# A change to a kernel

A Trainium2 kernel in raw Bass. Each change is traced through the code before it is run; then its result is given, and at the end why.

## The inputs

From the reference program:

~~~python
D_MODEL = 1024
BATCH = 1
SEQ = 256
DEPTH = 2
GRID_W = 64
HEAD_DIM = 64
N_HEADS_TOTAL = D_MODEL // HEAD_DIM
GROUP_HEADS = N_HEADS_TOTAL // 4
GROUP_KV_HEADS = GROUP_HEADS // 2
GQA_GROUP = GROUP_HEADS // GROUP_KV_HEADS
MIX_WIDTH = 4 * GROUP_HEADS * HEAD_DIM
ROPE_THETA = 10000.0
NORM_EPS = 1e-6
Q_BLOCK = 128
NEG_INF = -1e30
NA_WIN_ROWS = 8
NA_WIN_COLS = 16
MLA_Q_RANK = D_MODEL // 4
MLA_KV_RANK = D_MODEL // 8
MLA_NOPE = HEAD_DIM
MLA_ROPE = HEAD_DIM // 2
MLA_V = HEAD_DIM
SW_WINDOW = 128
D_FF = 2816
CONV_W = 3
SPLIT_SIZES = (
    GROUP_HEADS * HEAD_DIM, GROUP_HEADS * HEAD_DIM, GROUP_HEADS * HEAD_DIM,
    MLA_Q_RANK, MLA_KV_RANK, MLA_ROPE,
    GROUP_HEADS * HEAD_DIM, GROUP_KV_HEADS * HEAD_DIM, GROUP_KV_HEADS * HEAD_DIM,
    GROUP_HEADS * HEAD_DIM, GROUP_KV_HEADS * HEAD_DIM, GROUP_KV_HEADS * HEAD_DIM,
)
IN_COLS = sum(SPLIT_SIZES)
HEAD_DIM_2 = D_MODEL // 16
SB_HEADS = 6
ML_HEADS = 6
SG_GROUPS = 4
IN_WIDTH = sum(IN_SIZES)
def setup_inputs(seed=0):
    out = dict(first_inputs(seed))
    for name, value in second_inputs(seed + 1).items():
        if name != "x":
            out[name + "_2"] = value
    return out
def setup_inputs(seed=0):
    import zlib
    import numpy as np
    out = dict(_drawn_inputs(seed))
    spreads = {}
    factors = {'mla_q_gain': 2.866,
     'ax_q_gain': 3.139,
     'ax_k_gain': 3.065,
     'sw_sink': 8.0,
     'conv_b': 4.167,
     'norm1_g_2': 4.338,
     'sb_qn_g_2': 8.0,
     'sb_kn_g_2': 8.0,
     'ml_conv_b_2': 8.0,
     'ml_i_b_2': 64.0,
     'sg_vn_g_2': 8.0,
     'sg_b_2': 8.0,
     'out_g_2': 5.346,
     'norm2_g_2': 8.0}
    for name, (base, spread) in spreads.items():
        noise = np.random.default_rng([zlib.crc32(name.encode()), seed]).standard_normal(out[name].shape)
        drawn = base * np.exp(spread * noise) if base else spread * noise
        out[name] = jnp.asarray(drawn.astype(out[name].dtype))
    for name, factor in factors.items():
        out[name] = (out[name] * factor).astype(out[name].dtype)
    return out
~~~

## The kernel

This version passes the check below. Parts that the changes do not touch are left out, as marked.

~~~python
from collections import namedtuple
from contextlib import ExitStack
import numpy as np
import concourse.bass as bass
from concourse import mybir
F32 = mybir.dt.float32
F32R = mybir.dt.float32r
BF16 = mybir.dt.bfloat16
U32 = mybir.dt.uint32
ALU = mybir.AluOpType
ACT = mybir.ActivationFunctionType
AX = mybir.AxisListType.X
P = 128
T = 256
NT = T // P
D = 1024
KD = D // P
L = 2
HD = 64
EPS = 1e-6
# ... lines 21 to 28 left out
NF = FF // P
# ... lines 30 to 38 left out
    plan, at = {}, 0
# ... lines 40 to 48 left out
def build(nc, a, out, dbg=None, blocks=(1, 2)):
    with ExitStack() as ctx:
        sb = lambda name, shape, dt=F32: ctx.enter_context(nc.sbuf_tensor(name, shape, dt))
        X = sb("X", [P, NT, D])
        CON = sb("CON", [P, NCONST])
        ZERO = sb("ZERO", [P, 512], BF16)
        STAT = sb("STAT", [P, 192])
        HALF = sb("HALF", [P, 64])
        GAINS = sb("GAINS", [P, 5, L, KD])
        ARENA_N = 45824
        HT_AT = ARENA_N
# ... lines 60 to 62 left out
        bank = [ctx.enter_context(nc.psum_tensor(f"bank{i}", [P, 512], F32)) for i in range(8)]
# ... lines 64 to 67 left out
        def S(name):
            if name not in semaphores:
                semaphores[name] = nc.alloc_semaphore(name, row_loaded[-1].num + 1 + len(semaphores))
                numbers_used.add(semaphores[name].num)
            return semaphores[name]
# ... lines 73 to 85 left out
        ident = const("ident")
        def arena(at, n, parts=P):
# ... lines 88 to 100 left out
        HT_HI = view(parts(HT_AT, KD * T), (T, KD), (1, T))
        HT_LO = view(parts(HT_AT + KD * T, KD * T), (T, KD), (1, T))
        def mm3(out_ap, w_hi, w_lo, x_hi, x_lo, start, stop):
            mm = nc.tensor.matmul
            mm(out_ap, w_hi, x_hi, start=start, stop=False, skip_group_check=True)
            mm(out_ap, w_lo, x_hi, start=False, stop=False, skip_group_check=True)
            return mm(out_ap, w_hi, x_lo, start=False, stop=stop, skip_group_check=True)
# ... lines 108 to 115 left out
        def rope(dve, x1, x2, y1, y2, cos, sin, t1, t2):
# ... lines 117 to 124 left out
            tt(t2, x1, sin, ALU.mult)
            dve.drain()
# ... lines 127 to 221 stand in the diff
                u = parts(unit_at + (n % UNITS) * UNIT_N, UNIT_N)
                w = chunks[n // KD][1]
                return u[:, 0:w], u[:, 512:512 + w]
            def raw(n):
                return arena(raw_at + (n // 2 % PIECES) * PIECE_N + (n % 2) * 512, chunks[n // KD][1])
            def load(sp, q0, q1):
                for q in range(q0, q1):
                    if q >= PIECES:
                        sp.wait_ge(S(tag + "_lo"), 2 * (q - PIECES) + 2)
# ... lines 231 to 235 left out
            def high(act, n):
# ... lines 237 to 239 left out
                if n >= UNITS:
                    act.wait_ge(S(tag + "_used"), n - UNITS + 1)
                nc.scalar.copy(unit(n)[0], raw(n)).then_inc(S(tag + "_hi"), 1)
            def low(dve, n):
                dve.wait_ge(S(tag + "_hi"), n + 1)
                nc.vector.tensor_tensor(unit(n)[1], raw(n), unit(n)[0], ALU.subtract).then_inc(S(tag + "_lo"), 1)
            def highs(act, n0, n1):
                for n in range(n0, n1):
                    high(act, n)
# ... lines 249 to 264 stand in the diff
            up_raw_at, up_at = at + 12288, at + 4096
            down_raw_at, down_at = at, (at + 16384, at + 2048)
# ... lines 267 to 446 left out
            return stage(sp_up_early=sp_up_early, sp_down_early=sp_down_early, sp_rest=sp_rest, pe_early=pe_early, pe=pe, act_early=act_early, act=act,
                         dve_early=dve_early, dve=dve, out_bank=[[bank[2 * t + n] for n in range(2)] for t in range(NT)],
                         done=(s_("down_used"), NF + 2))
        def first_layers():
            RING_AT, UNIT_AT = 0, PIECES * PIECE_N
            MIX_AT = UNIT_AT + UNITS * UNIT_N
# ... lines 453 to 480 left out
            xn = shaped(post_gain_at + 2 * D, NT, D)
# ... lines 482 to 484 left out
            mix_post = arena(post_gain_at, D)
            ffn_post = arena(post_gain_at + D, D)
            FFN_AT = MIX_AT
            junk = shaped(FFN_AT + 18432, 2 * NT, 512)
            in_chunks = [(0, 416), (D_Q, 512), (C_Q, 512), (A_Q, 512), (A_V, 256)]
            out_chunks = [(n, 512) for n in range(0, D, 512)]
            in_linear, out_linear, ring = [], [], [0] * PIECES
            for l in range(L):
                in_linear.append(ring_linear(f"in1_{l}", a["w_in"][l].rearrange("(k p) n -> p k n", p=P), RING_AT, UNIT_AT,
                                             in_chunks, ring))
                ring = [ring[q] + len(range(q, in_linear[l].pieces, PIECES)) for q in range(PIECES)]
# ... lines 496 to 502 stand in the diff
                sp.dma_start(w_ukv, a["mla_w_ukv"][l, :, :]).then_inc(S(f"lat_params_{l}"), 16)
                sp.dma_start(ax_gain, a["ax_gain"][l:l + 1, :].broadcast_to([P, 384])).then_inc(S(f"ax_gain_{l}"), 16)
                sp.dma_start(sink, a["sw_sink"][l:l + 1, :].broadcast_to([P, 4])).then_inc(S(f"sink_loaded_{l}"), 16)
                sp.dma_start(arena(bias_at, 4 * NT * T), a["rpb_rows"][l, :, :]).then_inc(S(f"rpb_loaded_{l}"), 16)
            def mixing(l):
                s_ = lambda name: S(f"{name}_{l}")
                inp, out = in_linear[l], out_linear[l]
                n_chunks, n_units = len(in_chunks), inp.n_units
# ... lines 511 to 514 left out
                t1_at = mixed_at + 768
# ... lines 516 to 522 stand in the diff
                for x in (qb, kb):
# ... lines 524 to 544 left out
                NHD = len(heads)
# ... lines 546 to 556 left out
                def pool(pool):
                    pool.wait_ge(s_("lat_squares"), 1)
                    nc.gpsimd.tensor_scalar(ssB[:, 0:2], ssB[:, 0:2], 1.0 / 256, EPS, ALU.mult, ALU.add)
                    nc.gpsimd.tensor_scalar(ssB[:, 2:4], ssB[:, 2:4], 1.0 / 128, EPS, ALU.mult, ALU.add)
                    pool.drain()
                    nc.gpsimd.tensor_tensor(ssB, ssB, HALF[:, 0:4], ALU.pow).then_inc(s_("lat_rstd"), 1)
                    pool.wait_ge(s_("rpb_loaded"), 16)
                    pool.wait_ge(S("consts1_loaded"), 16)
                    for h in range(4):
                        last = nc.gpsimd.tensor_tensor(bias[:, h, :, :], bias[:, h, :, :], const("mask_na", (T, NT), (1, T)),
                                                       ALU.add)
                    last.then_inc(s_("bias_ready"), 1)
                    pool.wait_ge(s_("ax_sums"), 1)
                    nc.gpsimd.tensor_scalar(ssC[:, :, 0:4], ssC[:, :, 0:4], 1.0, HD * EPS, ALU.mult, ALU.add)
                    nc.gpsimd.tensor_scalar(ssC[:, :, 4:6], ssC[:, :, 4:6], 1.0 / HD, EPS, ALU.mult, ALU.add)
                    pool.drain()
                    nc.gpsimd.tensor_tensor(ssC, ssC, view(HALF[:, 0:12], (6, NT), (1, 6)), ALU.pow).then_inc(s_("ax_rstd"), 1)
                    for h in range(NHD):
                        pool.wait_ge(s_("att_recip"), h + 1)
                        nc.gpsimd.tensor_scalar(p_sb[:, h % 3, 1, :], p_sb[:, h % 3, 1, :], sums[:, h, 1:2], None,
                                                ALU.mult).then_inc(s_("att_probs_pool"), 1)
                def act(act):
                    junk = shaped(mixed_at + 1600, 256)
                    def taken(c):
                        n0, w = in_chunks[c]
                        act.wait_ge(S(f"in1_{l}_used"), KD * (c + 1))
# ... lines 583 to 585 left out
                    def lat_squares():
                        act.drain()
                        for t in range(NT):
                            nc.scalar.activation(junk, z[:, t, B_CQ:B_CQ + 256], ACT.Square, accum_out=ssB[:, t:t + 1])
                            act.drain()
                            last = nc.scalar.activation(junk[:, 0:128], z[:, t, B_CKV:B_CKV + 128], ACT.Square,
                                                        accum_out=ssB[:, 2 + t:3 + t])
# ... lines 593 to 601 left out
                    def lat_turned():
                        act.wait_ge(s_("lat_params"), 48)
                        for i in range(3):
                            act.wait_ge(s_("lat_turned"), i + 1)
                            nc.scalar.mul(latT[:, i, :], bank[i][:, 0:T], mla_gain[:, i:i + 1]).then_inc(s_("latT_ready"), 1)
# ... lines 607 to 630 left out
                    def out_turned(h):
                        act.wait_ge(s_("att_turned"), h + 1)
                        if h >= 2:
                            act.wait_ge(s_("att_values"), h - 1)
                        nc.scalar.copy(pT[:, h % 2, :, :], view(bank[2 + h % 2][:, :], (T, 2), (1, T))
                                       ).then_inc(s_("att_probsT"), 1)
                    def high_part(pair):
                        act.wait_ge(s_("att_values"), 2 * pair + 2)
                        nc.scalar.copy(HT_HI[:, pair, :], bank[4 + pair % 2][:, 0:T]).then_inc(s_("att_hi"), 1)
                    for n in range(UNITS, n_units):
# ... lines 641 to 654 left out
                        if (c, k) == (3, 7):
                            act.drain()
                            nc.scalar.activation(c_in, cqk, ACT.Square).then_inc(s_("ax_squares"), 1)
# ... lines 658 to 665 left out
                    for h in range(NHD):
# ... lines 667 to 669 left out
                        if h + 2 < NHD:
# ... lines 671 to 678 stand in the diff
                        return view(src[:, 0:1, base:base + 1], (stride, NT), (width, heads), (1, w))
# ... lines 680 to 728 left out
                    def scaled(h):
                        kind, i = heads[h][0], heads[h][6]
                        dve.wait_ge(s_("att_scores"), h + 1)
                        s = view(score_bank[h % 3][:, :], (T, NT), (1, T))
                        if masked[h]:
                            if h >= 3:
                                dve.wait_ge(s_("att_exp"), h - 2)
                            if kind == "na":
                                dve.wait_ge(s_("bias_ready"), 1)
                            add = bias[:, i, :, :] if kind == "na" else const("mask_sw", (T, NT), (1, T))
                            nc.vector.scalar_tensor_tensor(s_sb[:, h % 3, :, :], s, HD ** -0.5, add, ALU.mult, ALU.add
                                                           ).then_inc(s_("att_scaled"), 1)
                            s = s_sb[:, h % 3, :, :]
                            dve.drain()
                        last = nc.vector.tensor_reduce(nmax[:, h, :], s, AX, ALU.max, negate=True)
                        if kind == "sw":
                            dve.drain()
                            last = nc.vector.tensor_scalar(nmax[:, h, :], nmax[:, h, :], nsink[:, i:i + 1], None,
                                                           ALU.min)
                        last.then_inc(s_("att_max"), 1)
# ... lines 749 to 791 left out
                    for h in range(NHD):
                        if h + 1 < NHD:
                            normalised(h + 1)
                        if h + 3 < NHD:
                            scaled(h + 3)
                        if h >= 2 and h % 2 == 0:
# ... lines 798 to 805 stand in the diff
                        for i in range(3):
                            for t in range(NT):
                                last = nc.tensor.transpose(bank[i][:, t * P:(t + 1) * P], lat[:, t, i * P:(i + 1) * P], ident)
# ... lines 809 to 836 left out
                    def scores(h):
# ... lines 838 to 846 left out
                        for t in range(NT):
                            tok = slice(t * P, (t + 1) * P)
# ... lines 849 to 851 left out
                        last.then_inc(s_("att_scores"), 1)
                    def turn(h):
                        pe.wait_ge(s_("att_probs"), h + 1)
                        pe.wait_ge(s_("att_probs_pool"), h + 1)
                        if h >= 2:
                            pe.wait_ge(s_("att_probsT"), h - 1)
# ... lines 858 to 862 left out
                    def values(h):
                        pe.wait_ge(s_("att_probsT"), h + 1)
# ... lines 865 to 872 left out
                        last.then_inc(s_("att_values"), 1)
                    def out_bank(c, t):
                        return bank[2 * c + t]
                    def projected(n0, n1):
                        for n in range(n0, n1):
                            if n == 0:
# ... lines 879 to 891 stand in the diff
                        if (c, k) == (1, 4):
# ... lines 893 to 907 left out
                    for h in range(NHD):
                        turn(h)
                        if h + 3 < NHD:
                            scores(h + 3)
                        else:
# ... lines 913 to 931 stand in the diff
                    sp.wait_ge(*mixed.all_scores)
                    sp.dma_start(mix_post, a["mix_post_gain"][l:l + 1, :].broadcast_to([P, D])
                                 ).then_inc(S(f"mix_post_{l}"), 16)
                    up_down.sp_up_early(sp)
                    sp.wait_ge(*mixed.all_values)
                    up_down.sp_down_early(sp)
                    sp.dma_start(ffn_post, a["ffn_post_gain"][l:l + 1, :].broadcast_to([P, D])
                                 ).then_inc(S(f"ffn_post_{l}"), 16)
                    sp.wait_ge(*out.raw_free)
                    if l + 1 < L:
                        following.load(sp, 0, PIECES)
                    up_down.sp_rest(sp)
                    if l + 1 < L:
                        after_ffn.read(sp)
                        following.load(sp, PIECES, PIECES + 4)
# ... lines 947 to 985 stand in the diff
            first = in_linear[0]
            pre = pre_norm("norm", lambda t: (S(f"x_loaded{t}"), 16), 0, 0, xn)
            with nc.Block() as b:
                @b.sync
                def _(sp):
                    for t in range(NT):
                        sp.dma_start(X[:, t, :], a["x"][0, t * P:(t + 1) * P, :]).then_inc(S(f"x_loaded{t}"), 16)
# ... lines 993 to 998 left out
                    first.load(sp, PIECES, first.pieces)
                    for l in range(L):
                        mixings[l].sp(sp)
                        feedings[l].sp(sp)
                @b.gpsimd
# ... lines 1004 to 1016 stand in the diff
                    first.highs(act, 6, UNITS)
                    for l in range(L):
                        mixings[l].act(act)
                        feedings[l].act(act)
# ... lines 1021 to 1027 stand in the diff
                    first.lows(dve, 6, UNITS)
                    for l in range(L):
                        mixings[l].dve(dve)
                        feedings[l].dve(dve)
# ... lines 1032 to 1038 stand in the diff
        def second_layers():
            RING_AT, UNIT_AT = 0, PIECES * PIECE_N
            HEADS_AT, WQ_AT, XN_AT, KEYS_AT, GATES_AT, WORK_AT = 16384, 24576, 32768, 34816, 36864, 38688
            SLOTS_AT = [HEADS_AT + s * 2 * D for s in range(4)] + [s * 2 * D for s in (0, 1, 4, 5, 2, 3, 6, 7)]
            slot = [arena(at, 2 * D) for at in SLOTS_AT]
# ... lines 1044 to 1058 left out
            xn = shaped(XN_AT, NT, D)
# ... lines 1060 to 1092 left out
            def mixing_in(l, ring):
                n_chunks, n_units = len(in_chunks), KD * len(in_chunks)
# ... lines 1095 to 1112 left out
                def out_bank(c, i):
                    return bank[2 * (c % 2) + i]
                def load(sp, q0, q1):
# ... lines 1116 to 1123 left out
                def high(act, n):
# ... lines 1125 to 1130 left out
                def low(dve, n):
                    dve.wait_ge(S("in2_hi"), n + 1)
                    nc.vector.tensor_tensor(unit(n)[1], raw(n), unit(n)[0], ALU.subtract).then_inc(S("in2_lo"), 1)
                def act_take(act, c):
# ... lines 1135 to 1143 left out
                    else:
                        if c == 2:
                            act.wait_ge(S("mix2_params"), N_PARAMS)
                        for i in range(2):
                            f = d0 + i
                            nc.scalar.copy(qkc[:, f, :], out_bank(c, i)[:, 0:T])
                            last = nc.scalar.activation(qkm[:, f, :], out_bank(c, i)[:, 0:T], ACT.Identity,
                                                        scale=conv[:, f, 3:4], bias=conv[:, f, 4:5])
# ... lines 1152 to 1218 left out
                def dve(dve, attend):
# ... lines 1220 to 1229 left out
                    for n in range(UNITS, n_units):
# ... lines 1231 to 1270 left out
                        if (c, k) == (7, 3):
                            dve.drain()
                            tt(row(6), row(4), row(5), ALU.add).then_inc(S("m_ready"), 1)
# ... lines 1274 to 1306 left out
                def pool(pool):
                    nc.gpsimd.memset(vaug, 1.0).then_inc(S("vaug_ones"), 1)
                    pool.wait_ge(S("sb_sums"), 1)
                    nc.gpsimd.tensor_scalar(STAT[:, 0:24], STAT[:, 0:24], EPS, None, ALU.add)
                    pool.drain()
                    nc.gpsimd.tensor_tensor(STAT[:, 0:24], STAT[:, 0:24], HALF[:, 0:24], ALU.pow
                                            ).then_inc(S("sb_rstd"), 1)
                    pool.wait_ge(S("mix2_params"), N_PARAMS)
                    nc.gpsimd.tensor_tensor(sgw, sgw, const("tril_t", (0, SGG), (1, P)), ALU.mult).then_inc(S("sgw_ready"), 1)
                    pool.wait_ge(S("sgv_sums"), 1)
                    nc.gpsimd.tensor_scalar(STAT[:, 32:40], STAT[:, 32:40], 1.0 / HD, EPS, ALU.mult, ALU.add)
                    pool.drain()
                    nc.gpsimd.tensor_tensor(STAT[:, 32:40], STAT[:, 32:40], HALF[:, 0:8], ALU.pow
                                            ).then_inc(S("sgv_rstd"), 1)
                def pe(pe, attend):
# ... lines 1322 to 1343 left out
                        last.then_inc(S("cols_turned"), 1)
                    for n in range(n_units):
# ... lines 1346 to 1352 stand in the diff
                        hi, lo = unit(n)
                        for i in range(2):
                            part = slice(i * P, (i + 1) * P)
                            if kind == "rows":
                                last = mm3(out_bank(c, i)[:, 0:w], HT_HI[:, k, part], HT_LO[:, k, part], hi, lo,
# ... lines 1358 to 1406 left out
            HT = [shaped(HT_AT + t * 2 * D, KD, P) for t in range(NT)]
# ... lines 1408 to 1437 left out
            def mixing_out(l, ring, next_loads):
                w_view = a["w_out_2"][l].rearrange("(k p) n -> p k n", p=P)
                def gain(k):
                    return GAINS[:, 4, l, k:k + 1]
# ... lines 1442 to 1464 left out
                def used(x, j):
                    t, heads = groups[j]
                    return x[:, 0:(t + 1) * len(heads) * P]
# ... lines 1468 to 1470 left out
                def scaled(dve, j):
                    t, heads = groups[j]
                    if j == 0:
                        dve.wait_ge(S("consts2_loaded"), 16)
                    dve.wait_ge(S("sb_scores"), j + 1)
                    if t == 1:
                        first = lambda x: view(x, (2 * P, len(heads)), (1, P))
                        nc.vector.tensor_scalar(first(zs[j]), first(sb_bank[j]), HD ** -0.5, None, ALU.mult)
                    nc.vector.scalar_tensor_tensor(last_blocks(zs[j], j), last_blocks(sb_bank[j], j), HD ** -0.5,
                                                   const("strict_big", (0, len(heads)), (1, P)), ALU.mult, ALU.subtract
                                                   ).then_inc(S("sb_scaled"), 1)
# ... lines 1482 to 1634 left out
                def pool(pool):
                    def y_root(t):
                        pool.wait_ge(S("y_sums"), t + 1)
                        pool_rstd(pool, ss16[t], 1.0 / HD, 16).then_inc(S("y_rstd"), 1)
                    def x_root(t):
                        pool.wait_ge(S("x_sums"), t + 1)
                        nc.gpsimd.tensor_tensor(x_rstd[:, t:t + 1], xss[:, 2 * t:2 * t + 1], HALF[:, 0:1], ALU.pow
                                                ).then_inc(S("x_rstd"), 1)
                    y_root(0)
                    x_root(0)
                    y_root(1)
                    for i, (t, c) in enumerate(rows):
                        if i == 0:
                            pool.wait_ge(S("sb_values"), N_GROUPS)
                            pool.wait_ge(S("ml_values"), N_GROUPS)
                        if i == 4:
                            pool.wait_ge(S("out2_done"), 2 * NT - 1)
                        if i == 8:
                            pool.wait_ge(S("out2_done"), 2 * NT)
                        if i % TOPK == 0:
                            pool.wait_ge(S("picked_ready"), i // TOPK + 1)
                        if i >= SLOTS:
                            pool.wait_ge(S("row_used"), i - SLOTS + 1)
                        nc.gpsimd.indirect_dma_start(
                            out=slot[i % SLOTS], out_offset=None, in_=table[:, :],
                            in_offset=bass.IndirectOffsetOnAxis(ap=picked[:, t, c:c + 1], axis=0)
                        ).then_inc(row_loaded[i % SLOTS], 16)
                        if i == SLOTS + SUM_ROW - 3:
                            x_root(1)
# ... lines 1664 to 2087 left out
            for l in range(L):
                first = mixing_in(l, ring)
                ring = [ring[q] + len(range(q, first.pieces, PIECES)) for q in range(PIECES)]
# ... lines 2091 to 2097 stand in the diff
                        if l == 0:
                            first.load(sp, 0, PIECES)
                        load_params(sp, l)
                        first.load(sp, PIECES, first.pieces)
# ... lines 2102 to 2126 stand in the diff
                    b.gpsimd(rest_of.pool)
                    b.scalar(rest_of.act)
# ... lines 2129 to 2140 left out
        with nc.Block() as b:
            @b.sync
            def _(sp):
                sp.dma_start(out[0].rearrange("(t p) d -> p t d", p=P), X[:, :, :]).then_inc(S("stored"), 16)
                sp.wait_ge(S("stored"), 16)
def constants():
# ... lines 2147 to 2153 left out
    tok = (np.arange(2)[None, :] * P + p[:, None])
# ... lines 2155 to 2162 left out
    before = p[:, None] < p
# ... lines 2164 to 2179 left out
def lay_out(i):
    f = {k: np.asarray(v) for k, v in i.items()}
    cols = lambda g: np.ascontiguousarray(g.reshape(L, -1, P).transpose(0, 2, 1))
# ... lines 2183 to 2188 left out
    for at in (1696, 1184):
# ... lines 2190 to 2235 left out
~~~

## The check

Each version is built for the chip and then run in the instruction-level simulator with its race detector on. The run must end, and the outputs must be finite and agree with the reference within bounds. A version can fail by a data race, a semaphore race, a deadlock, NaN or inf, wrong values, a read of memory that it has not written, or a refusal by the build. The simulator fills memory that was never written with NaN and refuses most reads of bytes that still belong to an earlier tile.

## Change 1, to the kernel above

~~~diff
--- before.py
+++ after.py
@@ -127,95 +127,98 @@
             return tt(y2, t1, t2, ALU.add)
         def stage(**programs):
             return namedtuple("Stage", programs)(**programs)
-        def keep_busy(count):
+        def keep_busy(count, to=bank[7]):
             for _ in range(count):
-                nc.tensor.matmul(bank[7][:, :], ZERO[:, 0:P], ZERO[:, :], start=True, stop=True)
-        def post_norm(turn, done, out_bank, gain, gain_sem, mg, junk):
+                nc.tensor.matmul(to[:, :], ZERO[:, 0:P], ZERO[:, :], start=True, stop=True)
+        def post_norm(turn, done, out_bank, gain, gain_sem, mg, junk, by_half=False):
             tag = "post"
             before, before_x = 2 * NT * turn, NT * turn
             ss, rstd = STAT[:, 112:116], STAT[:, 116:118]
-            def act(act):
-                act.wait_ge(*done)
-                for t in range(NT):
-                    for n in range(2):
-                        if n == 1:
-                            act.wait_ge(S(tag + "_scaled"), before + 2 * t + 1)
-                        nc.scalar.activation(junk[:, 2 * t + n, :], out_bank[t][n][:, :], ACT.Square, scale=D ** -0.5,
-                                             accum_out=ss[:, 2 * t + n:2 * t + n + 1]).then_inc(S(tag + "_squares"), 1)
-            def pool(pool):
-                for t in range(NT):
-                    pool.wait_ge(S(tag + "_squares"), before + 2 * t + 2)
-                    nc.gpsimd.tensor_scalar(rstd[:, t:t + 1], ss[:, 2 * t:2 * t + 1], ss[:, 2 * t + 1:2 * t + 2], EPS,
-                                            ALU.add, ALU.add)
-                    pool.drain()
-                    nc.gpsimd.tensor_tensor(rstd[:, t:t + 1], rstd[:, t:t + 1], HALF[:, 0:1], ALU.pow
-                                            ).then_inc(S(tag + "_rstd"), 1)
-            def dve(dve):
-                dve.wait_ge(*done)
+            order = [(t, n) for n in range(2) for t in range(NT)] if by_half else [(t, n) for t in range(NT) for n in range(2)]
+            squares_of = [order.index((t, 1)) + 1 for t in range(NT)]
+            def act(act, i):
+                t, n = order[i]
+                act.wait_ge(*done(t, n))
+                if n == 1 and not by_half:
+                    act.wait_ge(S(tag + "_scaled"), before + 2 * t + 1)
+                nc.scalar.activation(junk[:, 2 * t + n, :], out_bank[t][n][:, :], ACT.Square, scale=D ** -0.5,
+                                     accum_out=ss[:, 2 * t + n:2 * t + n + 1]).then_inc(S(tag + "_squares"), 1)
+            def pool(pool, t):
+                pool.wait_ge(S(tag + "_squares"), before + squares_of[t])
+                nc.gpsimd.tensor_scalar(rstd[:, t:t + 1], ss[:, 2 * t:2 * t + 1], ss[:, 2 * t + 1:2 * t + 2], EPS,
+                                        ALU.add, ALU.add)
+                pool.drain()
+                nc.gpsimd.tensor_tensor(rstd[:, t:t + 1], rstd[:, t:t + 1], HALF[:, 0:1], ALU.pow
+                                        ).then_inc(S(tag + "_rstd"), 1)
+            def scaled(dve, t, n):
+                if turn_waits(t, n):
+                    dve.wait_ge(*turn_waits(t, n))
+                cols = slice(n * 512, (n + 1) * 512)
+                nc.vector.tensor_tensor(mg[:, t, cols], out_bank[t][n][:, :], gain[:, cols], ALU.mult
+                                        ).then_inc(S(tag + "_scaled"), 1)
+            def turn_waits(t, n):
+                if by_half:
+                    return S(tag + "_squares"), before + order.index((t, n)) + 1
+                return (S(tag + "_squares"), before + 2 * t + 1) if n == 0 else done(t, n)
+            def dve_scaled(dve):
                 dve.wait_ge(S(gain_sem), 16)
-                for t in range(NT):
-                    for n in (1, 0):
-                        if n == 0:
-                            dve.wait_ge(S(tag + "_squares"), before + 2 * t + 1)
-                        cols = slice(n * 512, (n + 1) * 512)
-                        nc.vector.tensor_tensor(mg[:, t, cols], out_bank[t][n][:, :], gain[:, cols], ALU.mult
-                                                ).then_inc(S(tag + "_scaled"), 1)
+                for t, n in ([(0, 0), (1, 0), (0, 1)] if by_half else [(0, 1), (0, 0), (1, 1), (1, 0)]):
+                    scaled(dve, t, n)
+            def dve_x(dve, t):
+                if by_half and t == 1:
+                    scaled(dve, 1, 1)
                 dve.drain()
-                for t in range(NT):
-                    dve.wait_ge(S(tag + "_rstd"), before_x + t + 1)
-                    nc.vector.scalar_tensor_tensor(X[:, t, :], mg[:, t, :], rstd[:, t:t + 1], X[:, t, :],
-                                                   ALU.mult, ALU.add).then_inc(S(tag + "_x"), 1)
-            def banks_read(pe):
-                read(pe)
+                dve.wait_ge(S(tag + "_rstd"), before_x + t + 1)
+                nc.vector.scalar_tensor_tensor(X[:, t, :], mg[:, t, :], rstd[:, t:t + 1], X[:, t, :],
+                                               ALU.mult, ALU.add).then_inc(S(tag + "_x"), 1)
             def read(eng):
                 eng.wait_ge(S(tag + "_squares"), before + 2 * NT)
                 eng.wait_ge(S(tag + "_scaled"), before + 2 * NT)
-            return stage(act=act, pool=pool, dve=dve, banks_read=banks_read, read=read,
+            return stage(act=act, pool=pool, dve_scaled=dve_scaled, dve_x=dve_x, read=read,
                          x_ready=lambda t: (S(tag + "_x"), before_x + t + 1))
-        def pre_norm(tag, x_ready, l, which, xn, banks_read=None, first=4, turn=0):
+        def pre_norm(tag, x_ready, l, which, xn, turn=0):
             ss = STAT[:, 120:122]
             before_t, before_k = NT * turn, KD * turn
+            def place(k):
+                return bank[4 + k // 4 * 2 + k % 2], k // 2 % 2 * T
             def gain(k):
                 return GAINS[:, which, l, k:k + 1]
-            def act_squares(act):
-                for t in range(NT):
-                    if x_ready:
-                        act.wait_ge(*x_ready(t))
-                    nc.scalar.activation(xn[:, t, :], X[:, t, :], ACT.Square, scale=D ** -0.5,
-                                         accum_out=ss[:, t:t + 1]).then_inc(S(tag + "_squares"), 1)
+            def act_squares(act, t):
+                if x_ready:
+                    act.wait_ge(*x_ready(t))
+                nc.scalar.activation(xn[:, t, :], X[:, t, :], ACT.Square, scale=D ** -0.5,
+                                     accum_out=ss[:, t:t + 1]).then_inc(S(tag + "_squares"), 1)
             def act_high(act):
                 for k in range(KD):
-                    act.wait_ge(S(tag + "_turned"), before_k + k + 1)
-                    nc.scalar.mul(HT_HI[:, k, :], bank[(k + first) % 8][:, 0:T], gain(k)).then_inc(S(tag + "_hi"), 1)
-            def pool(pool):
-                for t in range(NT):
-                    pool.wait_ge(S(tag + "_squares"), before_t + t + 1)
-                    nc.gpsimd.tensor_scalar(ss[:, t:t + 1], ss[:, t:t + 1], EPS, None, ALU.add)
-                    pool.drain()
-                    nc.gpsimd.tensor_tensor(ss[:, t:t + 1], ss[:, t:t + 1], HALF[:, 0:1], ALU.pow
-                                            ).then_inc(S(tag + "_rstd"), 1)
-            def dve_scale(dve):
-                for t in range(NT):
-                    dve.wait_ge(S(tag + "_rstd"), before_t + t + 1)
-                    nc.vector.tensor_scalar(xn[:, t, :], X[:, t, :], ss[:, t:t + 1], None, ALU.mult
-                                            ).then_inc(S(tag + "_xn"), 1)
+                    act.wait_ge(S(tag + "_turned"), before_k + ((2, 4, 4, 4)[k % 4] + k // 4 * 4))
+                    if k >= 2:
+                        act.wait_ge(S(tag + "_lo"), before_k + k - 1)
+                    to, at = place(k)
+                    nc.scalar.mul(HT_HI[:, k, :], to[:, at:at + T], gain(k)).then_inc(S(tag + "_hi"), 1)
+            def pool(pool, t):
+                pool.wait_ge(S(tag + "_squares"), before_t + t + 1)
+                nc.gpsimd.tensor_scalar(ss[:, t:t + 1], ss[:, t:t + 1], EPS, None, ALU.add)
+                pool.drain()
+                nc.gpsimd.tensor_tensor(ss[:, t:t + 1], ss[:, t:t + 1], HALF[:, 0:1], ALU.pow
+                                        ).then_inc(S(tag + "_rstd"), 1)
+            def dve_scale(dve, t):
+                dve.wait_ge(S(tag + "_rstd"), before_t + t + 1)
+                nc.vector.tensor_scalar(xn[:, t, :], X[:, t, :], ss[:, t:t + 1], None, ALU.mult
+                                        ).then_inc(S(tag + "_xn"), 1)
             def dve_low(dve):
                 for k in range(KD):
                     dve.wait_ge(S(tag + "_hi"), before_k + k + 1)
-                    nc.vector.scalar_tensor_tensor(HT_LO[:, k, :], bank[(k + first) % 8][:, 0:T], gain(k), HT_HI[:, k, :],
+                    to, at = place(k)
+                    nc.vector.scalar_tensor_tensor(HT_LO[:, k, :], to[:, at:at + T], gain(k), HT_HI[:, k, :],
                                                    ALU.mult, ALU.subtract).then_inc(S(tag + "_lo"), 1)
-            def pe(pe):
-                for t in range(NT):
-                    pe.wait_ge(S(tag + "_xn"), before_t + t + 1)
-                    for k in range(KD):
-                        if banks_read and t == 0 and k == 4:
-                            banks_read(pe)
-                        last = nc.tensor.transpose(bank[(k + first) % 8][:, t * P:(t + 1) * P],
-                                                   xn[:, t, k * P:(k + 1) * P], ident)
-                        if t == NT - 1:
-                            last.then_inc(S(tag + "_turned"), 1)
-            return stage(act_squares=act_squares, act_high=act_high, pool=pool, dve_scale=dve_scale, dve_low=dve_low,
-                         pe=pe, low=lambda k: (S(tag + "_lo"), before_k + max(2, k + 1)))
+            def pe(pe, t):
+                pe.wait_ge(S(tag + "_xn"), before_t + t + 1)
+                for k in (0, 2, 1, 3, 4, 6, 5, 7):
+                    to, at = place(k)
+                    last = nc.tensor.transpose(to[:, at + t * P:at + (t + 1) * P], xn[:, t, k * P:(k + 1) * P], ident)
+                    if t == NT - 1:
+                        last.then_inc(S(tag + "_turned"), 1)
+            return stage(act_squares=act_squares, act_high=act_high, pool=pool, dve_scale=dve_scale, dve_low=dve_low, pe=pe)
         def ring_linear(tag, w_view, raw_at, unit_at, chunks, ring):
             n_units = KD * len(chunks)
             def unit(n):
@@ -249,16 +252,19 @@
             def lows(dve, n0, n1):
                 for n in range(n0, n1):
                     low(dve, n)
-            def product(pe, n, to):
+            def half_product(pe, n, to, t):
                 c, k = n // KD, n % KD
                 pe.wait_ge(S(tag + "_lo"), n + 1)
                 hi, lo = unit(n)
+                tok = slice(t * P, (t + 1) * P)
+                return mm3(to(c, t)[:, 0:chunks[c][1]], HT_HI[:, k, tok], HT_LO[:, k, tok], hi, lo,
+                           k == 0, k == KD - 1)
+            def product(pe, n, to):
                 for t in range(NT):
-                    tok = slice(t * P, (t + 1) * P)
-                    last = mm3(to(c, t)[:, 0:chunks[c][1]], HT_HI[:, k, tok], HT_LO[:, k, tok], hi, lo,
-                               k == 0, k == KD - 1)
+                    last = half_product(pe, n, to, t)
                 last.then_inc(S(tag + "_used"), 1)
-            return stage(load=load, high=high, low=low, highs=highs, lows=lows, product=product, n_units=n_units,
+            return stage(load=load, high=high, low=low, highs=highs, lows=lows, product=product, half_product=half_product,
+                         used=lambda n: (S(tag + "_used"), n), n_units=n_units,
                          pieces=n_units // 2, done=(S(tag + "_used"), n_units), raw_free=(S(tag + "_lo"), n_units))
         def gated_ffn(tag, l, at, x_low):
             s_ = lambda name: S(tag + "_" + name)
@@ -496,7 +502,7 @@
                 out_linear.append(ring_linear(f"out1_{l}", a["w_out"][l].rearrange("(k p) n -> p k n", p=P), RING_AT, UNIT_AT,
                                               out_chunks, ring))
                 ring = [ring[q] + len(range(q, out_linear[l].pieces, PIECES)) for q in range(PIECES)]
-            ffn = [gated_ffn(f"ffn_{l}", l, FFN_AT, lambda k, l=l: (S("norm_lo"), KD * (2 * l + 1) + max(2, k + 1))) for l in range(L)]
+            ffn = [gated_ffn(f"ffn_{l}", l, FFN_AT, lambda k, l=l: (S("norm_lo"), KD * (2 * l + 1) + max(3, k + 1))) for l in range(L)]
             def load_params(sp, l):
                 sp.dma_start(mla_gain, a["mla_gain"][l, :, :]).then_inc(S(f"lat_params_{l}"), 16)
                 sp.dma_start(w_uq, a["mla_w_uq"][l].rearrange("(k p) n -> p k n", p=P)).then_inc(S(f"lat_params_{l}"), 16)
@@ -516,7 +522,7 @@
                 t2_at = t1_at + 400
                 cqk = z[:, :, C_Q:C_Q + 384]
                 def in_bank(c, t):
-                    return bank[4 + 2 * (c % 2) + t]
+                    return bank[t] if c == 0 else bank[4 + 2 * (c % 2) + t]
                 groups = []
                 for g in range(3):
                     groups.append((lambda t, g=g: rot_d[:, t, g * P:(g + 1) * P], P))
@@ -671,8 +677,10 @@
                             exps(h + 2)
                         if h in OUT_SPLIT:
                             out.high(act, OUT_SPLIT[h])
+                        if h >= NHD - 2:
+                            out.highs(act, KD + 2 * (h + 2 - NHD), KD + 2 * (h + 2 - NHD) + 2)
                     high_part(NHD // 2 - 1)
-                    out.highs(act, KD, out.n_units)
+                    out.highs(act, KD + 4, out.n_units)
                 def dve(dve):
                     tt = nc.vector.tensor_tensor
                     def half(src, stride, base, heads, width, w):
@@ -798,8 +806,10 @@
                             low_part(h // 2 - 1)
                         if h in OUT_SPLIT:
                             out.low(dve, OUT_SPLIT[h])
+                        if h >= NHD - 2:
+                            out.lows(dve, KD + 2 * (h + 2 - NHD), KD + 2 * (h + 2 - NHD) + 2)
                     low_part(NHD // 2 - 1)
-                    out.lows(dve, KD, out.n_units)
+                    out.lows(dve, KD + 4, out.n_units)
                 def pe(pe):
                     def lat_turned():
                         pe.wait_ge(s_("lat_ready"), NT)
@@ -879,13 +889,18 @@
                                 pe.wait_ge(s_("att_scaled"), masked_until[NHD - 2])
                             if n < KD:
                                 pe.wait_ge(s_("att_lo"), n + 1)
-                            if n == KD:
-                                pe.wait_ge(s_("att_probsT"), NHD)
                             out.product(pe, n, out_bank)
+                    def projected_by_half():
+                        pe.wait_ge(s_("att_probsT"), NHD)
+                        for n in range(KD, out.n_units):
+                            last = out.half_product(pe, n, out_bank, 0)
+                        last.then_inc(s_("out_half"), 1)
+                        for n in range(KD, out.n_units):
+                            out.half_product(pe, n, out_bank, 1).then_inc(out.used(n)[0], 1)
                     for n in range(n_units):
                         c, k = n // KD, n % KD
                         if c == 0:
-                            pe.wait_ge(S("norm_lo"), KD * 2 * l + max(2, k + 1))
+                            pe.wait_ge(S("norm_lo"), KD * 2 * l + k + 1)
                         if k == 0 and c >= 2:
                             pe.wait_ge(s_("taken"), c - 1)
                         inp.product(pe, n, in_bank)
@@ -913,19 +928,22 @@
                             n = 2 * (h + 3 - NHD)
                             projected(n, n + 2)
                         values(h)
-                    projected(6, out.n_units)
+                    projected(6, KD)
+                    projected_by_half()
                 return stage(sp=sp, pool=pool, act=act, dve=dve, pe=pe,
-                             all_scores=(s_("att_scores"), NHD), all_values=(s_("att_values"), NHD))
+                             all_scores=(s_("att_scores"), NHD), all_values=(s_("att_values"), NHD), out_half=(s_("out_half"), 1))
             def feeding(l):
                 out, up_down, mixed = out_linear[l], ffn[l], mixings[l]
                 out_bank = [[bank[2 * c + t] for c in range(2)] for t in range(NT)]
-                after_mix = post_norm(2 * l, out.done, out_bank, mix_post, f"mix_post_{l}", xn, junk)
-                mid = pre_norm("norm", after_mix.x_ready, l, 1, xn, after_mix.banks_read, turn=2 * l + 1)
-                after_ffn = post_norm(2 * l + 1, up_down.done, up_down.out_bank, ffn_post, f"ffn_post_{l}",
+                projected = {(0, 0): out.used(KD), (1, 0): out.used(KD), (0, 1): mixed.out_half, (1, 1): out.done}
+                after_mix = post_norm(2 * l, lambda t, n: projected[t, n], out_bank, mix_post, f"mix_post_{l}", xn, junk,
+                                      by_half=True)
+                mid = pre_norm("norm", after_mix.x_ready, l, 1, xn, turn=2 * l + 1)
+                after_ffn = post_norm(2 * l + 1, lambda t, n: up_down.done, up_down.out_bank, ffn_post, f"ffn_post_{l}",
                                       xn, junk)
                 if l + 1 < L:
                     following = in_linear[l + 1]
-                    pre = pre_norm("norm", after_ffn.x_ready, l + 1, 0, xn, after_ffn.banks_read, turn=2 * l + 2)
+                    pre = pre_norm("norm", after_ffn.x_ready, l + 1, 0, xn, turn=2 * l + 2)
                 def nothing(eng, n0, n1):
                     pass
                 def sp(sp):
@@ -947,39 +965,55 @@
                         load_params(sp, l + 1)
                         following.load(sp, PIECES + 4, following.pieces)
                 def pool(pool):
-                    after_mix.pool(pool)
-                    mid.pool(pool)
-                    after_ffn.pool(pool)
+                    for t in range(NT):
+                        after_mix.pool(pool, t)
+                        mid.pool(pool, t)
+                    for t in range(NT):
+                        after_ffn.pool(pool, t)
                     if l + 1 < L:
-                        pre.pool(pool)
+                        for t in range(NT):
+                            pre.pool(pool, t)
                 def act(act):
+                    for i in range(3):
+                        after_mix.act(act, i)
+                    mid.act_squares(act, 0)
                     up_down.act_early(act)
-                    after_mix.act(act)
-                    mid.act_squares(act)
+                    after_mix.act(act, 3)
+                    mid.act_squares(act, 1)
                     mid.act_high(act)
                     up_down.act(act, following.highs if l + 1 < L else nothing)
-                    after_ffn.act(act)
+                    for i in range(4):
+                        after_ffn.act(act, i)
                     if l + 1 < L:
-                        pre.act_squares(act)
+                        for t in range(NT):
+                            pre.act_squares(act, t)
                         pre.act_high(act)
                 def dve(dve):
+                    after_mix.dve_scaled(dve)
+                    after_mix.dve_x(dve, 0)
+                    mid.dve_scale(dve, 0)
                     up_down.dve_early(dve)
-                    after_mix.dve(dve)
-                    mid.dve_scale(dve)
+                    after_mix.dve_x(dve, 1)
+                    mid.dve_scale(dve, 1)
                     mid.dve_low(dve)
                     up_down.dve(dve, following.lows if l + 1 < L else nothing)
-                    after_ffn.dve(dve)
+                    after_ffn.dve_scaled(dve)
+                    for t in range(NT):
+                        after_ffn.dve_x(dve, t)
                     if l + 1 < L:
-                        pre.dve_scale(dve)
+                        for t in range(NT):
+                            pre.dve_scale(dve, t)
                         pre.dve_low(dve)
                 def pe(pe):
                     up_down.pe_early(pe)
-                    keep_busy(32)
-                    mid.pe(pe)
+                    mid.pe(pe, 0)
+                    keep_busy(20, bank[0])
+                    mid.pe(pe, 1)
                     up_down.pe(pe)
                     if l + 1 < L:
                         keep_busy(32)
-                        pre.pe(pe)
+                        for t in range(NT):
+                            pre.pe(pe, t)
                 return stage(sp=sp, pool=pool, act=act, dve=dve, pe=pe)
             mixings = [mixing(l) for l in range(L)]
             feedings = [feeding(l) for l in range(L)]
@@ -1004,13 +1038,15 @@
                 def _(pool):
                     nc.gpsimd.memset(HALF[:, :], -0.5)
                     pool.drain()
-                    pre.pool(pool)
+                    for t in range(NT):
+                        pre.pool(pool, t)
                     for l in range(L):
                         mixings[l].pool(pool)
                         feedings[l].pool(pool)
                 @b.scalar
                 def _(act):
-                    pre.act_squares(act)
+                    for t in range(NT):
+                        pre.act_squares(act, t)
                     first.highs(act, 0, 6)
                     act.wait_ge(S("gains_loaded"), 16)
                     pre.act_high(act)
@@ -1021,7 +1057,8 @@
                 @b.vector
                 def _(dve):
                     nc.vector.memset(ZERO[:, :], 0.0)
-                    pre.dve_scale(dve)
+                    for t in range(NT):
+                        pre.dve_scale(dve, t)
                     first.lows(dve, 0, 6)
                     dve.wait_ge(S("gains_loaded"), 16)
                     pre.dve_low(dve)
@@ -1032,7 +1069,8 @@
                 @b.tensor
                 def _(pe):
                     pe.wait_ge(S("consts_loaded"), 16)
-                    pre.pe(pe)
+                    for t in range(NT):
+                        pre.pe(pe, t)
                     for l in range(L):
                         mixings[l].pe(pe)
                         feedings[l].pe(pe)
@@ -1346,7 +1384,7 @@
                         c, k = n // KD, n % KD
                         kind, n0, w, d0 = in_chunks[c]
                         if c == 0:
-                            pe.wait_ge(S("pre2_lo"), max(2, k + 1))
+                            pe.wait_ge(S("pre2_lo"), k + 1)
                         pe.wait_ge(S("in2_lo"), n + 1)
                         if k == 0 and c >= 2:
                             pe.wait_ge(S("in2_taken_act"), c - 1)
@@ -2091,7 +2129,7 @@
                 after = [ring[q] + 1 for q in range(PIECES)]
                 rest_of = mixing_out(l, ring, mixing_in(l + 1, after).load if l + 1 < L else None)
                 ring = after
-                pre = pre_norm("pre2", None, l, 2, xn, first=0)
+                pre = pre_norm("pre2", None, l, 2, xn)
                 with nc.Block() as b:
                     @b.sync
                     def _(sp):
@@ -2102,25 +2140,29 @@
                         rest_of.load_out(sp)
                     @b.gpsimd
                     def _(pool):
-                        pre.pool(pool)
+                        for t in range(NT):
+                            pre.pool(pool, t)
                         first.pool(pool)
                     @b.scalar
                     def _(act):
-                        pre.act_squares(act)
+                        for t in range(NT):
+                            pre.act_squares(act, t)
                         first.act_early(act, 0, 6)
                         pre.act_high(act)
                         first.act_early(act, 6, UNITS)
                         first.act(act, rest_of)
                     @b.vector
                     def _(dve):
-                        pre.dve_scale(dve)
+                        for t in range(NT):
+                            pre.dve_scale(dve, t)
                         first.dve_early(dve, 0, 6)
                         pre.dve_low(dve)
                         first.dve_early(dve, 6, UNITS)
                         first.dve(dve, rest_of)
                     @b.tensor
                     def _(pe):
-                        pre.pe(pe)
+                        for t in range(NT):
+                            pre.pe(pe, t)
                         first.pe(pe, rest_of)
                 with nc.Block() as b:
                     b.sync(rest_of.sp)
~~~

### Trace

1. Hunks in order.
- `keep_busy` takes a target bank (default `bank[7]`).
- `post_norm` is split per (t, n), with `by_half` ordering and `done` now a function.
- `pre_norm` moves its transposes from `bank[(k + first) % 8]` to `place(k)`, two k per bank in banks 4 to 7. `banks_read` and `low` are dropped.
- `ring_linear` gains `half_product` and `used`.
- The ffn wait becomes `max(3, k + 1)`.
- `in_bank(0, t)` becomes `bank[t]`.
- Units 8 to 11 of `out` are cast at h = NHD-2 and NHD-1.
- `projected_by_half` adds semaphore `out_half`.
- `feeding` interleaves token halves.
- The second layers drop `first=0` and `max(2, ...)`.

2. `place(k)`: k=0 is bank 4 at 0, k=1 bank 5 at 0, k=2 bank 4 at 256, k=3 bank 5 at 256. k=4 and 6 are bank 6, k=5 and 7 bank 7. All eight 256-column ranges are distinct, and each fits 512 columns.

3. Can ACT read a bank that PE still writes? PE at t=1 goes 0,2,1,3,4,6,5,7, so `_turned` 2 means bank 4 is complete, 4 bank 5, 6 bank 6, 8 bank 7. ACT waits 2,4,4,4,6,8,8,8 for k=0..7. Each value covers the whole bank, and matmul-class writes complete in order.

4. Can ACT and DVE read one bank together? ACT at k waits `_lo` >= k-1, so low(k-2) has finished. The only low that may run beside high(k) is k-1, of the other parity, hence another bank (k=4: bank 6 against bank 5). DVE at k waits `_hi` >= k+1. ACT can then be at k+1 only, in another bank. No cycle: high(2) needs low(0), which needs high(0).

5. First transposes of a turn: are banks 4 to 7 free? In `mid`, PE has passed `projected(6, KD)`, which waits `att_lo` 8, so the last reads of the value banks 4 and 5 are over. Score banks are read before the probabilities that `turn` awaited. For `pre` after the ffn, the old code already wrote banks 4 to 7 for k=0..3 with only the `xn` wait; banks 0 to 3 were the ones needing `banks_read`, and no transpose goes there now.

6. `keep_busy(20, bank[0])` overwrites (t0, n0), since `out_bank[t][n]` is `bank[2n+t]`. It follows `mid.pe(pe, 0)`, which waits for the first `xn`. That increment comes from `dve_scale(0)`, after `dve_x(0)`, whose drain follows `scaled(0,0)`; `scaled(0,0)` itself waited for ACT's square of that bank. Both readers are finished. Bank 3, still being read, is not touched.

7. `by_half` counts: order is (0,0),(1,0),(0,1),(1,1), so `squares_of` = [3, 4]. Pool at t=0 reads ss 0 and 1, both present at 3. DVE `scaled` waits for index+1 squares: 1, 2, 3, then 4 for (1,1), so ACT and DVE never share a bank. Totals stay 4 squares and 4 scaled per turn, matching `before`.

8. Non-half order after the ffn: squares (0,0),(0,1),(1,0),(1,1). DVE goes (0,1) on `done`, (0,0) on 1, (1,1) on `done`, (1,0) on 3. ACT (0,1) waits scaled 1, ACT (1,1) scaled 3. These are the former waits.

9. `mg` and the pre-norm buffer are both `xn`. `mid.act_squares(0)` overwrites `xn[:,0,:]` only after `post_x` counts `dve_x(0)`, the last reader of `mg[:,0,:]`. Later `scaled(1,1)` writes only `xn[:,1,:]`, while PE may read `xn[:,0,:]`. Disjoint ranges.

10. Do the earlier writes of `junk` and `mg` hit live attention data? They start at `out.used(KD)` = 8. PE gives it after all `values` and after `att_lo` 8, so probabilities and mixed values are consumed. Units still in use lie below `MIX_AT`. HT is written only after x(1), which needs `out.done`.

11. `projected_by_half`: `att_probsT` NHD frees banks 2 and 3. Units 8 to 15 go to bank 2, then `out_half` is raised; then the same units to bank 3 with `_used` rising 9 to 16. ACT's (0,1) reads bank 2 while PE writes bank 3.

12. Does the first half-pass need more units than it may hold? `high(15)` waits `_used` >= 15-UNITS+1 while `_used` is 8, so UNITS must be at least 8. The definition is left out. In the second layers ring and units sit below `HEADS_AT` 16384; with 1024 elements each, 8 pieces and 8 units fill it exactly. Printed `6, UNITS` also suggests more than 6. This fits 8, though it is not proven.

13. Early casts: ACT at h=NHD-2 does 8 and 9, needing used 1 and 2 under UNITS=8. PE raises these at h=NHD-3 before `values`, on probabilities normalised one DVE trip before. At NHD-1, 10 and 11 need 3 and 4, raised at NHD-2 before `values`. `highs` 12 to 15 need 5 to 8; `high_part` and `low_part` of the last pair precede them. No cycle. `OUT_SPLIT` is left out; units 0 to 7 must be cast before h=NHD-2 ends its split line.

14. `in_bank(0,t)` = banks 0 and 1. For l=1 the ffn results there are read before `pre`'s low, which `norm_lo` counts. Chunk 2 reuses banks 4 and 5 whose transposes were read by `norm_lo` 8, awaited at k=7. Chunk 1 likewise finds 6 and 7 free. `lat_turned` writes banks 0 to 2 after `lat_ready` NT, downstream of `lat_squares` over both tokens of chunk 0's copies.

15. The ffn wait 3 covers k=0,1,2, so bank 4 is free and bank 5 still holds k=3. If the first up product writes bank 5 too, it races with DVE's low(3). Those lines are left out. The value 3 is exactly what bank 4 alone requires, whereas two banks would require 4. The printed lines show no write to bank 5.

16. Feeding order: Pool goes post 0, norm 0, post 1, norm 1. ACT squares 0..2, norm square 0, `act_early`, square 3. DVE x(0), scale(0), `dve_early`, x(1). PE needs xn 1, then xn 2. Every wait points to an earlier item. `act_early` no longer precedes the first squares, but those depend only on projection work ahead of `pe_early`.

17. Second layers: chunk 0 writes banks 0 and 1, transposes sit in 4 to 7, so `pre2_lo` k+1 suffices; k=7 covers all before chunk 1 and later. The preceding Block has ended.

18. Forecast: no fault follows from the printed lines. The riskiest access is the ffn's first write beside unread bank 5, held by `max(3, k + 1)` only if that write uses bank 4; next come UNITS and `OUT_SPLIT`. The overwrite of bank 0 closes on the `_xn` wait. The version should pass.

Verdict before the run: it passes the check (chance of passing: 75 in 100).

### Result

The version passed the check. It also gave the right result on a Trainium2 chip.

## Why change 1 passed

A near version failed with a data race:

~~~text
PsumBankConflict: PSUM bank conflict (core 0): Activation READ(bank4) and the earlier PE WRITE(bank4) both use PSUM bank 4, partitions 0-31, and nothing orders them: the earlier instruction is PE instruction #11 and engine Activation is only synchronized with PE instructions through #9.
Prior Instruction I-2961 :  PE Matmult out=[dt.float32@bank4_set+384:[[512, 128], [1, 128]]] in=[dt.float32@CON_set:[[640, 128], [1, 128]], dt.float32@ARENA_set+42704:[[49920, 128], [1, 128]]] start_tensor_calc=True stop_tensor_calc=True is_transpose=True tile_size=(128, 128) tile_position=(0, 0)  update:S[norm_turned]++1
[cut]
~~~

From that version to this one:

~~~diff
--- before.py
+++ after.py
@@ -128,7 +128,7 @@
         def stage(**programs):
             return namedtuple("Stage", programs)(**programs)
-        def keep_busy(count):
+        def keep_busy(count, to=bank[7]):
             for _ in range(count):
-                nc.tensor.matmul(bank[7][:, :], ZERO[:, 0:P], ZERO[:, :], start=True, stop=True)
+                nc.tensor.matmul(to[:, :], ZERO[:, 0:P], ZERO[:, :], start=True, stop=True)
         def post_norm(turn, done, out_bank, gain, gain_sem, mg, junk, by_half=False):
             tag = "post"
@@ -191,5 +191,5 @@
             def act_high(act):
                 for k in range(KD):
-                    act.wait_ge(S(tag + "_turned"), before_k + k + 1)
+                    act.wait_ge(S(tag + "_turned"), before_k + ((2, 4, 4, 4)[k % 4] + k // 4 * 4))
                     if k >= 2:
                         act.wait_ge(S(tag + "_lo"), before_k + k - 1)
@@ -214,5 +214,5 @@
             def pe(pe, t):
                 pe.wait_ge(S(tag + "_xn"), before_t + t + 1)
-                for k in range(KD):
+                for k in (0, 2, 1, 3, 4, 6, 5, 7):
                     to, at = place(k)
                     last = nc.tensor.transpose(to[:, at + t * P:at + (t + 1) * P], xn[:, t, k * P:(k + 1) * P], ident)
@@ -1008,5 +1008,5 @@
                     up_down.pe_early(pe)
                     mid.pe(pe, 0)
-                    keep_busy(20)
+                    keep_busy(20, bank[0])
                     mid.pe(pe, 1)
                     up_down.pe(pe)
~~~

The most exposed place is `place(k)`, which puts two turned blocks in one PSUM bank: k = 0 and 2 in bank 4, 1 and 3 in bank 5, 4 and 6 in bank 6, 5 and 7 in bank 7. ACT's first read of a bank must therefore follow both of PE's second-token transposes there. The order `for k in (0, 2, 1, 3, 4, 6, 5, 7)` and the wait `(2, 4, 4, 4)[k % 4] + k // 4 * 4` give counts 2, 4, 4, 4, 6, 8, 8, 8, each covering the whole bank. The wait on `_lo` for k >= 2 keeps ACT and DVE in different banks.

The near version turned in plain order and waited for `k + 1`. After the eight first-token transposes, #9 is k = 0 of the second token and #11 is k = 2. The message fits: the write is at `bank4_set+384`, which is 256 + 128, and ACT is synchronized only through #9. ACT's read is likely that of k = 0, whose columns 0 to 255 do not overlap the write; the shared bank is the conflict.

The deciding rule comes from the message and agrees with the Trainium skill's PSUM page, which has PSUM guarded by bank and quadrant, not by address.

The trace in hindsight. The forecast was right. Step 3 decided it: its `_turned` values 2, 4, 6 and 8 for complete banks recount correctly, and step 4 separates ACT from DVE. Step 15 left open whether the first up product writes bank 5 while k = 3 is unread; steps 12 and 13 left open `UNITS` and `OUT_SPLIT`. The clean run shows no race or deadlock from them under the checker, and the chip gave the right result. Steps 12, 13 and 15 rested on left-out lines, as did part of step 5 (score-bank reads) and of step 14 (the path to `lat_ready`).

To carry over. When a change packs two PSUM results into one bank, check that the first reader's wait covers every write to that bank, not just the columns read, and recount the semaphore in the order in which the writer issues.
